# A change to a kernel

A Trainium2 kernel in Tile for eight cores. Each change is traced through the code before it is run; then its result is given, and at the end why.

## The inputs

From the reference program:

~~~python
D_MODEL = 1024
BATCH = 1
SEQ = 2048
DEPTH = 1
CHUNK = 64
GM_BLOCK = 128
GM_HEADS = 4
GM_HEAD_DIM = 128
GM_DIM = GM_HEADS * GM_HEAD_DIM
HG_HEADS = 4
HG_DK = 128
HG_DV = 128
HG_FDIM = HG_HEADS * HG_DK
HG_IDIM = HG_HEADS * HG_DV
N_BRANCH = 2
D_FF = 2816
CONV_W = 3
EPS = 1e-6
TINY = 1e-30
LB_MAX = 0.999
IN_SIZES = (GM_DIM, GM_DIM, HG_FDIM, HG_FDIM, HG_IDIM, HG_IDIM, N_BRANCH * D_MODEL)
IN_COLS = 2 * GM_DIM + 2 * HG_FDIM + 2 * HG_IDIM + N_BRANCH * D_MODEL
kernel_name = "hybrid_gmlp_hgrn2_convffn_trunk"
_drawn_inputs = setup_float32
def setup_float32(seed: int = 0) -> dict:
    key = jax.random.key(0)
    ks = jax.random.split(key, 20)
    f32 = jnp.float32
    def nrm(k, shape, scale):
        return jax.random.normal(k, shape, f32) * scale
    return {
        "x": nrm(ks[0], (BATCH, SEQ, D_MODEL), 1.0),
        "mix_norm": 1.0 + nrm(ks[1], (DEPTH, D_MODEL), 0.05),
        "w_in": nrm(ks[2], (DEPTH, D_MODEL, IN_COLS), D_MODEL ** -0.5),
        "gm_ln_g": 1.0 + nrm(ks[3], (DEPTH, GM_DIM), 0.05),
        "gm_ln_b": nrm(ks[4], (DEPTH, GM_DIM), 0.02),
        "gm_ws": nrm(ks[5], (DEPTH, GM_HEADS, GM_BLOCK, GM_BLOCK), GM_BLOCK ** -0.5),
        "gm_bs": 1.0 + nrm(ks[6], (DEPTH, GM_HEADS, GM_BLOCK), 0.1),
        "hg_lb_logits": nrm(ks[7], (DEPTH, HG_FDIM), 0.5),
        "hg_norm_g": 1.0 + nrm(ks[8], (DEPTH, HG_DV), 0.05),
        "w_br_gm": nrm(ks[9], (DEPTH, GM_DIM, D_MODEL), GM_DIM ** -0.5),
        "w_br_hg": nrm(ks[10], (DEPTH, HG_IDIM, D_MODEL), HG_IDIM ** -0.5),
        "w_out": nrm(ks[11], (DEPTH, D_MODEL, D_MODEL), D_MODEL ** -0.5),
        "ffn_norm": 1.0 + nrm(ks[12], (DEPTH, D_MODEL), 0.05),
        "w_up": nrm(ks[13], (DEPTH, D_MODEL, 2 * D_FF), D_MODEL ** -0.5),
        "conv_w": nrm(ks[14], (DEPTH, CONV_W, 2 * D_FF), CONV_W ** -0.5),
        "conv_b": nrm(ks[15], (DEPTH, 2 * D_FF), 0.02),
        "w_down": nrm(ks[16], (DEPTH, D_FF, D_MODEL), D_FF ** -0.5),
        "final_norm": 1.0 + nrm(ks[17], (D_MODEL,), 0.05),
    }
def setup_float32(seed=0):
    import zlib
    import numpy as np
    out = dict(_drawn_inputs(seed))
    spreads = {}
    factors = {'gm_ln_g': 4.112,
     'gm_ln_b': 8.0,
     'hg_norm_g': 3.474,
     'conv_b': 4.232,
     'gm_bs': 2.955,
     'ffn_norm': 2.711}
    for name, (base, spread) in spreads.items():
        noise = np.random.default_rng([zlib.crc32(name.encode()), seed]).standard_normal(out[name].shape)
        drawn = base * np.exp(spread * noise) if base else spread * noise
        out[name] = __import__('jax').numpy.asarray(drawn.astype(out[name].dtype))
    for name, factor in factors.items():
        out[name] = (out[name] * factor).astype(out[name].dtype)
    return out
def setup_inputs():
    return {k: jnp.asarray(v).astype(jnp.bfloat16) for k, v in setup_float32(0).items()}
~~~

## The kernel

This version passes the check below.

~~~python
import numpy as np
from concourse import mybir, bass
from concourse.masks import make_identity
from concourse.libnrt import PhysicalAddress, get_dma_mask_from_physical, logical_to_physical_core_id
from concourse.kernels.custom_comms.operand import DstId, remote_transfer
AF = mybir.ActivationFunctionType
OP = mybir.AluOpType
F32 = mybir.dt.float32
BF = mybir.dt.bfloat16
D = 1024
TOK = 256
NH = 4
DFF = 2816
EPS = 1e-6
TINY = 1e-30
ALL = [list(range(8))]
def input_shard_spec():
    return {"x": (None, ("core_a", "core_b", "hbm"), None)}
def _rank_table():
    t = np.zeros((8, 128, 24), np.float32)
    for p in range(8):
        for r in range(8):
            t[p, :, r] = 1.0 if r < p else 0.0
            t[p, :, 8 + r] = 0.0 if r < p else 1.0
            t[p, :, 16 + r] = 1.0 if r == p - 1 else 0.0
    return t.reshape(8, 128 * 24)
def _level_masks():
    m = np.zeros((128, 6, 32), np.int32)
    for p in range(128):
        j = p % 32
        for i in range(32):
            m[p, 0, i] = 1 if i == j else 0
            for li, h in enumerate((1, 2, 4, 8, 16)):
                ok = (j // (2 * h) == i // (2 * h)) and (j // h) % 2 == 0 and (i // h) % 2 == 1
                m[p, 1 + li, i] = 1 if ok else 0
    return m
def kernel(tc, ins, outs):
    nc = tc.nc
    PE, V, S, G = nc.tensor, nc.vector, nc.scalar, nc.gpsimd
    out = outs[0]
    x_d = ins["x"]
    w_in = ins["w_in"][0].rearrange("(k p) c -> p k c", p=128)
    w_up = ins["w_up"][0].rearrange("(k p) c -> p k c", p=128)
    w_down = ins["w_down"][0].rearrange("(k p) c -> p k c", p=128)
    w_gm = ins["w_br_gm"][0].rearrange("(k p) c -> p k c", p=128)
    w_hg = ins["w_br_hg"][0].rearrange("(k p) c -> p k c", p=128)
    w_o = ins["w_out"][0].rearrange("(k p) c -> p k c", p=128)
    from contextlib import ExitStack
    ET = mybir.EngineType
    with ExitStack() as es:
        cp = es.enter_context(tc.tile_pool(name="const", bufs=1))
        pp = es.enter_context(tc.tile_pool(name="persist", bufs=1))
        sm_ = es.enter_context(tc.tile_pool(name="small", bufs=8))
        wp = es.enter_context(tc.tile_pool(name="wts", bufs=8))
        ps = es.enter_context(tc.tile_pool(name="psum", bufs=2, space=bass.MemoryType.PSUM))
        es1 = ExitStack()
        sp = es1.enter_context(tc.tile_pool(name="act", bufs=1))
        tp = es1.enter_context(tc.tile_pool(name="tmp", bufs=2))
        ms = ExitStack()
        ms.enter_context(tc.manual_schedule(engines={ET.PE, ET.Activation, ET.DVE, ET.Pool, ET.SP}))
        side = [0]
        def pa4(shape, dt, name):
            return ps.tile(shape, dt, name=name, tag="a", bufs=4)
        def pbc(shape, dt, name):
            side[0] ^= 1
            return ps.tile(shape, dt, name=name, tag="bc"[side[0]])
        def wtile(src):
            t = wp.tile([128, src.shape[1], src.shape[2]], BF, name="w", tag="w")
            nc.sync.dma_start(out=t[:], in_=src)
            return t
        def wgrp(w, c0, n=512):
            return wtile(w[:, :, c0:c0 + n])
        xs = sp.tile([128, 2, D], BF, name="xs")
        nc.sync.dma_start(out=xs[:, 0, :], in_=x_d[0, 0:128, :])
        stg = cp.tile([44, 9, 128], BF, name="stg")
        S.dma_start(out=stg[0:8, 4, :], in_=ins["mix_norm"][0].rearrange("(k p) -> k p", p=128))
        nc.sync.dma_start(out=xs[:, 1, :], in_=x_d[0, 128:256, :])
        wfh = []
        for i in range(2):
            t = sp.tile([128, 8, 256], BF, name=f"wf{i}")
            nc.sync.dma_start(out=t[:], in_=w_in[:, :, 1536 + 256 * i:1792 + 256 * i])
            wfh.append(t)
        wsn = cp.tile([128, 4, 128], BF, name="wsn")
        nc.sync.dma_start(out=wsn[:], in_=ins["gm_ws"][0].rearrange("h i j -> i h j"))
        nc.sync.dma_start(out=stg[0:4, 7, :], in_=ins["gm_ln_g"][0].rearrange("(h p) -> h p", p=128))
        nc.sync.dma_start(out=stg[0:4, 8, :], in_=ins["gm_ln_b"][0].rearrange("(h p) -> h p", p=128))
        nc.sync.dma_start(out=stg[:, 0:3, :], in_=ins["conv_w"][0].rearrange("t (c p) -> c t p", p=128))
        nc.sync.dma_start(out=stg[:, 3, :], in_=ins["conv_b"][0].rearrange("(c p) -> c p", p=128))
        nc.sync.dma_start(out=stg[0:8, 5, :], in_=ins["ffn_norm"][0].rearrange("(k p) -> k p", p=128))
        nc.sync.dma_start(out=stg[0:1, 6, :], in_=ins["hg_norm_g"][:, :])
        wq = wgrp(w_in, 1024)
        wi = wgrp(w_in, 2048)
        wog = wgrp(w_in, 2560)
        wgt = [wgrp(w_in, 3072)]
        mk = cp.tile([128, 6, 32], mybir.dt.int32, name="mk")
        mtab = nc.inline_tensor(_level_masks(), name="level_masks")
        nc.sync.dma_start(out=mk[:], in_=mtab[:, :, :])
        pid = nc.sync.partition_id()
        rt = cp.tile([128, 24], F32, name="rt")
        rtab = nc.inline_tensor(_rank_table(), name="rank_table")
        nc.sync.dma_start(out=rt[:], in_=rtab[bass.ds(pid, 1), :].rearrange("o (p c) -> (o p) c", p=128))
        bs = cp.tile([128, NH, 128], BF, name="bs")
        nc.sync.dma_start(out=bs[:], in_=ins["gm_bs"][0].partition_broadcast(128))
        warm = cp.tile([128, 512], BF, name="warm")
        V.memset(warm[:], 0.0)
        ident = cp.tile([128, 128], BF, name="ident")
        make_identity(nc, ident[:])
        onesq = cp.tile([128, 128], BF, name="onesq")
        V.memset(onesq[:], 1.0)
        mhalf = cp.tile([128, 8], F32, name="mhalf")
        V.memset(mhalf[:], -0.5)
        zer = cp.tile([128, TOK], F32, name="zer")
        V.memset(zer[:], 0.0)
        bs256 = sp.tile([128, NH, TOK], F32, name="bs256", tag="C4")
        V.memset(bs256[:, :, TOK - 1:TOK], 1.0)
        AS = sp.tile([128, 8, 32], BF, name="AS")
        V.memset(AS[:], 0.0)
        pwm = pa4([128, 512], F32, "pwm")
        for i in range(8):
            PE.matmul(pwm[:], lhsT=warm[:, 0:128], rhs=warm[:], start=True, stop=True)
        g1f = cp.tile([128, 8], F32, name="g1f")
        pg = pa4([128, 8], BF, "pg")
        PE.transpose(pg[:], stg[0:8, 4, :], ident[0:8, 0:8])
        st_all = sp.tile([128, 8, 520], BF, name="st_all", tag="big1")
        hal_all = sp.tile([128, 8, 16], BF, name="hal_all")
        ccx = ExitStack()
        cc = ccx.enter_context(tc.collective(replica_groups=ALL, shared_outs=[st_all[:], hal_all[:]], sems=2))
        def rpow(ss, n):
            rr = sm_.tile([128, n], F32, name="rr", tag="rr", bufs=8)
            G.tensor_tensor(rr[:], ss, mhalf[:, 0:n], OP.pow)
            return rr
        def stat(name):
            return sm_.tile([128, 1], F32, name=name, tag="ss", bufs=16)
        def transp(src, tags):
            pts = [ps.tile([128, 5 - 2 * i, 128], BF, name="pt", tag=tags[i]) for i in range(2)]
            for kt in range(8):
                PE.transpose(pts[kt // 5][:, kt % 5, :], src[:, kt * 128:(kt + 1) * 128], ident[:])
            return pts
        def evac_T(pts, dst, g):
            for k0, k1 in ((0, 2), (2, 5)):
                V.tensor_tensor(dst[:, k0:k1, :], pts[0][:, k0:k1, :], g[:, k0:k1].unsqueeze(2).broadcast_to([128, k1 - k0, 128]), OP.mult)
            for kk in range(3):
                S.activation(dst[:, 5 + kk, :], pts[1][:, kk, :], AF.Copy, scale=g[:, 5 + kk:6 + kk])
        KORD = (0, 1, 5, 2, 3, 4, 6, 7)
        hT = sp.tile([128, 8, TOK], BF, name="hT", tag="B4")
        xn = sp.tile([128, 2, D], BF, name="xn", tag="A4")
        Bp = sp.tile([128, NH, TOK], F32, name="Bp")
        AT = sp.tile([128, NH, 2, 128], BF, name="AT")
        def xstat(b):
            sA, sB = stat("sA"), stat("sB")
            junk = tp.tile([128, 512], BF, name="junk", tag="junk", bufs=4)
            S.activation(junk[:], xs[:, b, 0:512], AF.Square, accum_out=sA[:])
            junk = tp.tile([128, 512], BF, name="junk", tag="junk", bufs=4)
            V.scalar_tensor_tensor(junk[:], xs[:, b, 512:D], 1.0, xs[:, b, 512:D], OP.mult, OP.mult, accum_out=sB[:])
            V.tensor_scalar(sB[:], sB[:], 1.0 / D, EPS, OP.mult, OP.add)
            return sA, sB
        def xrstd(sA, sB):
            t = stat("t")
            V.tensor_scalar(t[:], sA[:], 1.0 / D, sB[:], OP.mult, OP.add)
            return rpow(t[:], 1)
        def busy(n):
            for i in range(n):
                PE.matmul(pwm[:], lhsT=warm[:, 0:128], rhs=warm[:], start=True, stop=True)
        cst = cp.tile([128, 4 * 44 + 17], F32, name="cst")
        wsT = cp.tile([128, 4, 128], BF, name="wsT")
        g2f = cst[:, 176:184]
        gvf = cst[:, 184:188]
        bvf = cst[:, 188:192]
        gnf = cst[:, 192:193]
        def cwf(t, c):
            return cst[:, t * 44 + c:t * 44 + c + 1]
        st0 = xstat(0)
        r0 = xrstd(*st0)
        st1 = xstat(1)
        for hf in range(2):
            V.tensor_scalar(xn[:, 0, hf * 512:(hf + 1) * 512], xs[:, 0, hf * 512:(hf + 1) * 512], r0[:], None, OP.mult)
        r1 = xrstd(*st1)
        V.tensor_copy(g1f[:], pg[:])
        busy(2)
        pts = transp(xn[:, 0, :], "bc")
        evac_T(pts, hT[:, :, 0:128], g1f)
        busy(1)
        G.tensor_tensor(xn[:, 1, 0:512], xs[:, 1, 0:512], r1[:].broadcast_to([128, 512]), OP.mult)
        V.tensor_scalar(xn[:, 1, 512:D], xs[:, 1, 512:D], r1[:], None, OP.mult)
        G.memset(Bp[:], 1.0)
        G.memset(AT[:], 0.0)
        def mmT(dst, w, c, rhs, nk=8, order=None):
            order = order or range(nk)
            for i, kt in enumerate(order):
                PE.matmul(dst, lhsT=w[:, kt, c * 128:(c + 1) * 128], rhs=rhs(kt), start=i == 0, stop=i == nk - 1)
        def unit_T(w, pr):
            p = pa4([128, 2, TOK], F32, "pp")
            for c in range(2):
                mmT(p[:, c, :], w, pr * 2 + c, lambda kt: hT[:, kt, :])
            return p
        def unit_N(w, b):
            p = pa4([128, 512], F32, "pn")
            for kt in range(8):
                PE.matmul(p[:], lhsT=hT[:, kt, b * 128:(b + 1) * 128], rhs=w[:, kt, :], start=kt == 0, stop=kt == 7)
            return p
        fg = sp.tile([128, NH, TOK], F32, name="fg")
        kk_ = sp.tile([128, NH, TOK], F32, name="kk", tag="D4")
        kb = sp.tile([128, NH, TOK], BF, name="kb", tag="E2")
        pf = [pa4([128, 2, TOK], F32, "pp") for _ in range(2)]
        def fmm(pr, c, b):
            mmT(pf[pr][:, c, b * 128:(b + 1) * 128], wfh[pr], c, lambda kt: hT[:, kt, b * 128:(b + 1) * 128], order=KORD)
        fmm(0, 0, 0)
        pts = transp(xn[:, 1, :], "bc")
        evac_T(pts, hT[:, :, 128:256], g1f)
        fmm(0, 1, 0)
        fmm(1, 0, 0)
        fmm(1, 1, 0)
        for pr in range(2):
            for c in range(2):
                fmm(pr, c, 1)
        pc = pbc([128, 4 * 44 + 18], BF, "pc")
        for t in range(4):
            PE.transpose(pc[:, t * 44:(t + 1) * 44], stg[:, t, :], ident[0:44, 0:44])
        PE.transpose(pc[:, 176:184], stg[0:8, 5, :], ident[0:8, 0:8])
        PE.transpose(pc[:, 184:188], stg[0:4, 7, :], ident[0:4, 0:4])
        PE.transpose(pc[:, 188:192], stg[0:4, 8, :], ident[0:4, 0:4])
        PE.transpose(pc[:, 192:193], stg[0:1, 6, :], ident[0:1, 0:1])
        ptw = pbc([128, 4, 128], BF, "ptw")
        for h in range(4):
            PE.transpose(ptw[:, h, :], wsn[:, h, :], ident[:])
        for pr in range(2):
            p = pf[pr]
            hp = slice(2 * pr, 2 * pr + 2)
            S.activation(fg[:, hp, :], p[:], AF.Sigmoid)
            S.activation(kk_[:, hp, :], p[:], AF.Sigmoid, scale=-1.0)
            V.tensor_scalar(fg[:, hp, :], fg[:, hp, :], TINY, None, OP.max)
            for h in (2 * pr, 2 * pr + 1):
                V.tensor_tensor_scan(out=bs256[:, h, 0:TOK - 1][:, ::-1], data0=fg[:, h, 1:TOK][:, ::-1],
                                     data1=zer[:, 0:TOK - 1], initial=1.0, op0=OP.mult, op1=OP.max)
            V.tensor_tensor(kb[:, hp, :], kk_[:, hp, :], bs256[:, hp, :], OP.mult)
        S.activation(wsT[:], ptw[:], AF.Copy)
        S.activation(cst[:], pc[:, 0:193], AF.Copy)
        G.memset(wsT[64:128, :, 0:64], 0.0)
        st_mine = sp.tile([128, 520], BF, name="st_mine")
        V.tensor_tensor(st_mine[:, 512:520].bitcast(F32), bs256[:, :, 0], fg[:, :, 0], OP.mult)
        qq = sp.tile([128, NH, TOK], F32, name="qq", tag="ya")
        Mq = tp.tile([128, NH, TOK], BF, name="Mq", tag="M", bufs=5)
        Mk = tp.tile([128, NH, TOK], BF, name="Mk", tag="M", bufs=5)
        S.activation(Mk[:], kk_[:], AF.Copy)
        for pr in range(2):
            p = unit_T(wq, pr)
            sg = tp.tile([128, 2, TOK], F32, name="sg", tag="sg")
            S.activation(sg[:], p[:], AF.Sigmoid)
            V.tensor_tensor(qq[:, 2 * pr:2 * pr + 2, :], sg[:], p[:], OP.mult)
        Fp = fg
        ATf = AT[:].rearrange("p h b i -> p (h b) i")
        AX = sp.tile([128, NH, 128], BF, name="AX")
        def lv(t, h):
            return t[:].rearrange("p h t -> p (h t)").rearrange("p (n two s) -> p n two s", two=2, s=h)
        Ms = {}
        def lvl_vec(li, fill=None):
            hs = 1 << li
            n = NH * TOK // (2 * hs)
            M = tp.tile([128, NH, TOK], BF, name="M", tag="M", bufs=5)
            Ms[li] = M
            if hs == 1:
                S.activation(lv(M, hs)[:, :, 0, :], lv(kk_, hs)[:, :, 0, :], AF.Copy)
            else:
                G.tensor_tensor(lv(M, hs)[:, :, 0, :], lv(kk_, hs)[:, :, 0, :], lv(Bp, hs)[:, :, 0, :], OP.mult)
            if hs < 128:
                G.tensor_tensor(lv(Bp, hs)[:, :, 0, :], lv(Bp, hs)[:, :, 0, :],
                                lv(Fp, hs)[:, :, 1, hs - 1:hs].broadcast_to([128, n, hs]), OP.mult)
            V.tensor_tensor(lv(M, hs)[:, :, 1, :], lv(qq, hs)[:, :, 1, :], lv(Fp, hs)[:, :, 1, :], OP.mult)
            if fill is not None:
                fill()
            V.tensor_tensor(lv(Fp, hs)[:, :, 1, :], lv(Fp, hs)[:, :, 1, :],
                            lv(Fp, hs)[:, :, 0, hs - 1:hs].broadcast_to([128, n, hs]), OP.mult)
        pls = {}
        def lvl_small(key, mk_s, mk_m):
            p = pbc([128, 8, 32], F32, "psm")
            pls[key] = p
            for h in range(NH):
                for b in range(2):
                    for s in range(4):
                        t0 = b * 128 + s * 32
                        PE.matmul(p[s * 32:(s + 1) * 32, h * 2 + b, :], lhsT=mk_s[:, h, t0:t0 + 32], rhs=mk_m[:, h, t0:t0 + 32],
                                  start=True, stop=True, tile_position=(0, s * 32))
        def lvl_sel(key):
            V.copy_predicated(AS[:], mk[:, key:key + 1, :].broadcast_to([128, 8, 32]), pls.pop(key)[:])
        def lvl_big(li):
            M = Ms[li]
            if li == 5:
                p = pbc([128, 8, 32], F32, "p32")
                for h in range(NH):
                    for b in range(2):
                        for s in (0, 2):
                            t0 = b * 128 + s * 32
                            PE.matmul(p[s * 32:(s + 1) * 32, h * 2 + b, :], lhsT=M[:, h, t0:t0 + 32], rhs=M[:, h, t0 + 32:t0 + 64],
                                      start=True, stop=True, tile_position=(0, s * 32))
                for s in (0, 2):
                    S.activation(ATf[s * 32:(s + 1) * 32, :, (s + 1) * 32:(s + 2) * 32], p[s * 32:(s + 1) * 32, :, :], AF.Copy)
            elif li == 6:
                p = pbc([128, 8, 64], F32, "p64")
                for h in range(NH):
                    for b in range(2):
                        t0 = b * 128
                        PE.matmul(p[0:64, h * 2 + b, :], lhsT=M[:, h, t0:t0 + 64], rhs=M[:, h, t0 + 64:t0 + 128], start=True, stop=True)
                S.activation(ATf[0:64, :, 64:128], p[0:64, :, :], AF.Copy)
            else:
                p = pbc([128, NH, 128], F32, "p128")
                for h in range(NH):
                    PE.matmul(p[:, h, :], lhsT=M[:, h, 0:128], rhs=M[:, h, 128:256], start=True, stop=True)
                S.activation(AX[:], p[:], AF.Copy)
        cb = cp.tile([128, NH, 128], F32, name="cb")
        prs = pbc([128, NH, 128], F32, "prs")
        PE.matmul(prs[:], lhsT=onesq[:], rhs=wsT[:], start=True, stop=True)
        def mixbias():
            for h in range(NH):
                V.scalar_tensor_tensor(cb[:, h, :], prs[:, h, :], bvf[:, h:h + 1], bs[:, h, :], OP.mult, OP.add)
        gts = sp.tile([128, 16, TOK], BF, name="gts", tag="big2")
        def gate(u):
            p = unit_T(wgt[u // 2], u % 2)
            S.activation(gts[:, 2 * u:2 * u + 2, :], p[:], AF.Sigmoid)
        vv = sp.tile([128, 2, 512], BF, name="vv")
        kbT = sp.tile([128, NH, 2, 128], BF, name="kbT", tag="F2")
        og = sp.tile([128, 2, 512], BF, name="og")
        def ogate(b):
            p = unit_N(wog, b)
            sg = tp.tile([128, 512], F32, name="sg", tag="sg")
            S.activation(sg[:], p[:], AF.Sigmoid)
            def mul():
                V.tensor_tensor(og[:, b, :], sg[:], p[:], OP.mult)
            return mul
        S.activation(Mq[:], qq[:], AF.Copy)
        pk = pbc([128, NH, 2, 128], BF, "pk")
        for h in range(NH):
            for b in range(2):
                PE.transpose(pk[:, h, b, :], kb[:, h, b * 128:(b + 1) * 128], ident[:])
        lvl_vec(0, lambda: V.tensor_copy(kbT[:], pk[:]))
        for b in range(2):
            p = unit_N(wi, b)
            S.activation(vv[:, b, :], p[:], AF.Copy)
        lvl_vec(1, mixbias)
        og0 = ogate(0)
        pS = pbc([128, NH, 128], F32, "pS")
        for h in range(NH):
            for b in range(2):
                PE.matmul(pS[:, h, :], lhsT=kbT[:, h, b, :], rhs=vv[:, b, h * 128:(h + 1) * 128], start=b == 0, stop=b == 1)
        S.activation(st_mine[:, 0:512], pS[:].rearrange("p h e -> p (h e)"), AF.Copy)
        lvl_small(0, Mk, Mq)
        lvl_small(1, Ms[0], Ms[0])
        lvl_vec(2, og0)
        n = cc.remote_dma_broadcast_einops(st_all[:], st_mine[:], remote_sem=cc.sems[0], repeat="R p f -> S p R f")
        gsync = cp.tile([1, 8], BF, name="gsync")
        nc.sync.dma_start(out=gsync[:], in_=st_mine[0:1, 0:8])
        wgt.append(wgrp(w_in, 3584))
        wgt.append(wgrp(w_in, 4096))
        wgt.append(wgrp(w_in, 4608))
        wv = wgrp(w_in, 512)
        wu = wgrp(w_in, 0)
        wgm = wtile(w_gm)
        whg = wtile(w_hg)
        wo = [wgrp(w_o, 0), wgrp(w_o, 512)]
        lvl_sel(0)
        og1 = ogate(1)
        lvl_small(2, Ms[1], Ms[1])
        lvl_vec(3, og1)
        lvl_sel(1)
        gate(0)
        lvl_small(3, Ms[2], Ms[2])
        lvl_sel(2)
        lvl_vec(4)
        gate(1)
        lvl_small(4, Ms[3], Ms[3])
        lvl_sel(3)
        dall = sp.tile([128, 8, 4], F32, name="dall")
        cw = sp.tile([128, 7, 4], F32, name="cw")
        Sf = sp.tile([128, NH, 128], F32, name="Sf")
        Sb = sp.tile([128, NH, 128], BF, name="Sb")
        def fold(r):
            for h in range(NH):
                if r == 0:
                    V.tensor_scalar(Sf[:, h, :], st_all[:, 0, h * 128:(h + 1) * 128], cw[:, 0, h:h + 1], None, OP.mult)
                else:
                    V.scalar_tensor_tensor((Sb if r == 6 else Sf)[:, h, :], st_all[:, r, h * 128:(h + 1) * 128], cw[:, r, h:h + 1],
                                           Sf[:, h, :], OP.mult, OP.add)
        def state_w():
            cc.wait_inc(cc.sems[0], n, acquire=[st_all[:]])
            V.tensor_tensor(dall[:], st_all[:, :, 512:520].bitcast(F32), rt[:, 0:8].unsqueeze(2).broadcast_to([128, 8, 4]), OP.mult)
            V.memset(cw[:, 6, :], 1.0)
            V.tensor_tensor(dall[:], dall[:], rt[:, 8:16].unsqueeze(2).broadcast_to([128, 8, 4]), OP.add)
            for h in range(NH):
                V.tensor_tensor_scan(out=cw[:, 0:6, h][:, ::-1], data0=dall[:, 1:7, h][:, ::-1],
                                     data1=zer[:, 0:6], initial=1.0, op0=OP.mult, op1=OP.max)
            V.tensor_tensor(cw[:], cw[:], rt[:, 0:7].unsqueeze(2).broadcast_to([128, 7, 4]), OP.mult)
        lvl_vec(5)
        gate(2)
        lvl_small(5, Ms[4], Ms[4])
        lvl_vec(6, state_w)
        lvl_sel(4)
        gate(3)
        lvl_big(5)
        lvl_vec(7, lambda: fold(0))
        lvl_sel(5)
        for q in range(4):
            V.tensor_copy(ATf[q * 32:(q + 1) * 32, :, q * 32:(q + 1) * 32], AS[q * 32:(q + 1) * 32, :, :])
        gate(4)
        lvl_big(6)
        E = sp.tile([128, NH, TOK], BF, name="E", tag="E2")
        V.tensor_tensor(E[:], qq[:], Fp[:], OP.mult)
        gate(5)
        lvl_big(7)
        for r in range(1, 7):
            fold(r)
        gate(6)
        gate(7)
        vln = sp.tile([128, 2, 512], BF, name="vln")
        ug = sp.tile([128, NH, TOK], BF, name="ug", tag="G2")
        ub = sp.tile([128, NH, TOK], BF, name="ub")
        bT = sp.tile([128, NH, TOK], BF, name="bT", tag="F2")
        aT = sp.tile([128, NH, TOK], BF, name="aT", tag="H2")
        vst = {}
        def vmm(b):
            p = unit_N(wv, b)
            ge = tp.tile([128, 512], F32, name="ge", tag="ge")
            S.activation(ge[:], p[:], AF.Gelu)
            vst[b] = ge
        def vstat(b):
            ge = vst[b]
            st6 = tp.tile([128, 6], F32, name="st6", tag="st6")
            V.bn_stats(st6[:], ge[:])
            mv = tp.tile([128, 2], F32, name="mv", tag="mv")
            V.bn_aggr(mv[:], st6[:])
            V.tensor_scalar(mv[:, 1:2], mv[:, 1:2], EPS, None, OP.add)
            vst[b] = (ge, mv, rpow(mv[:, 1:2], 1))
        def vnorm(b):
            ge, mv, rs = vst[b]
            V.tensor_scalar(vln[:, b, :], ge[:], mv[:, 0:1], rs[:], OP.subtract, OP.mult)
        def ugelu(pr):
            p = unit_T(wu, pr)
            S.activation(ug[:, 2 * pr:2 * pr + 2, :], p[:], AF.Gelu)
            for h in (2 * pr, 2 * pr + 1):
                G.tensor_tensor(ub[:, h, :].rearrange("p (b i) -> p b i", b=2), ug[:, h, :].rearrange("p (b i) -> p b i", b=2),
                                cb[:, h:h + 1, :].broadcast_to([128, 2, 128]), OP.mult)
        hgo = {}
        def hg_out(b):
            po = pbc([128, NH, 128], F32, "po")
            for h in range(NH):
                hs_ = slice(h * 128, (h + 1) * 128)
                PE.matmul(po[:, h, :], lhsT=AT[:, h, b, :], rhs=vv[:, b, hs_], start=True, stop=False)
                if b == 1:
                    PE.matmul(po[:, h, :], lhsT=AX[:, h, :], rhs=vv[:, 0, hs_], start=False, stop=False)
                PE.matmul(po[:, h, :], lhsT=E[:, h, b * 128:(b + 1) * 128], rhs=Sb[:, h, :], start=False, stop=True)
            m4 = tp.tile([128, NH], F32, name="m4", tag="m4")
            for h in range(NH):
                sq = tp.tile([128, 128], BF, name="sq", tag="sq", bufs=2)
                S.activation(sq[:], po[:, h, :], AF.Square, accum_out=m4[:, h:h + 1])
            V.tensor_scalar(m4[:], m4[:], 1.0 / 128.0, EPS, OP.mult, OP.add)
            hgo[b] = (po, rpow(m4[:], NH))
        def hg_norm(b):
            po, rm = hgo[b]
            bn = tp.tile([128, NH, 128], BF, name="bn", tag="bn")
            for h in range(NH):
                V.scalar_tensor_tensor(bn[:, h, :], po[:, h, :], rm[:, h:h + 1], og[:, b, h * 128:(h + 1) * 128], OP.mult, OP.mult)
            hgo[b] = bn
        def hg_T(b):
            bn = hgo[b]
            pt2 = pbc([128, NH, 128], BF, "pt2")
            for h in range(NH):
                PE.transpose(pt2[:, h, :], bn[:, h, :], ident[:])
            V.tensor_scalar(bT[:, :, b * 128:(b + 1) * 128], pt2[:], gnf, None, OP.mult)
        hg_out(0)
        vmm(0)
        hg_out(1)
        hg_norm(0)
        vstat(0)
        vmm(1)
        hg_T(0)
        hg_norm(1)
        vstat(1)
        ugelu(0)
        hg_T(1)
        vnorm(0)
        vnorm(1)
        ugelu(1)
        dmy = sm_.tile([128, 1], F32, name="dmy", tag="dmy", bufs=1)
        S.activation(dmy[:], mhalf[:, 0:1], AF.Silu)
        for h in range(NH):
            pm = (pa4 if h < 2 else pbc)([128, TOK], F32, "pm")
            for b in range(2):
                PE.matmul(pm[:, b * 128:(b + 1) * 128], lhsT=vln[:, b, h * 128:(h + 1) * 128], rhs=wsT[:, h, :], start=True, stop=True)
            V.scalar_tensor_tensor(aT[:, h, :], pm[:], gvf[:, h:h + 1], ug[:, h, :], OP.mult, OP.mult)
        yT = sp.tile([128, 8, TOK], BF, name="yT", tag="C4")
        ya = sp.tile([128, 8, TOK], BF, name="ya", tag="ya")
        for c in range(8):
            pb = pa4([128, TOK], F32, "pb")
            mmT(pb[:], whg, c, lambda kt: bT[:, kt, :], nk=4)
            V.tensor_tensor(ya[:, c, :], pb[:], gts[:, 8 + c, :], OP.mult)
            if c >= 4:
                V.tensor_tensor(aT[:, c - 4, :], aT[:, c - 4, :], ub[:, c - 4, :], OP.add)
        for c in range(8):
            pa = pa4([128, TOK], F32, "pa")
            mmT(pa[:], wgm, c, lambda kt: aT[:, kt, :], nk=4)
            t2 = tp.tile([128, TOK], BF, name="t2", tag="t2", bufs=3)
            V.tensor_tensor(t2[:], pa[:], gts[:, c, :], OP.mult)
            (G if c % 2 == 0 else V).tensor_tensor(yT[:, c, :], ya[:, c, :], t2[:], OP.add)
        wup = {}
        def load_up(c4):
            n = 512 if c4 < 5 else 256
            wup[c4] = (wgrp(w_up, c4 * 512, n), wgrp(w_up, DFF + c4 * 512, n))
        load_up(0)
        wdt = [pp.tile([128, 4, D], BF, name="wd0")]
        def load_down(c4):
            n = 4 if c4 < 5 else 2
            nc.sync.dma_start(out=wdt[c4][:], in_=w_down[:, c4 * 4:c4 * 4 + n, :])
        load_down(0)
        load_up(1)
        load_up(2)
        xm = pp.tile([128, 2, D], F32, name="xm")
        h2n = sp.tile([128, 2, D], BF, name="h2n", tag="D4")
        h2T = pp.tile([128, 8, 2 + TOK], BF, name="h2T")
        halo = sp.tile([128, 16], BF, name="halo")
        wst = {}
        def wout(b, c0, n):
            p = pa4([128, n], F32, "pw")
            for kt in range(8):
                PE.matmul(p[:], lhsT=yT[:, kt, b * 128:(b + 1) * 128], rhs=wo[c0 // 512][:, kt, c0 % 512:c0 % 512 + n],
                          start=kt == 0, stop=kt == 7)
            def add():
                V.tensor_tensor(xm[:, b, c0:c0 + n], p[:], xs[:, b, c0:c0 + n], OP.add)
            return add
        def wsq(b, c0, n):
            junk = tp.tile([128, 512], BF, name="junk", tag="junk", bufs=4)
            s, t = stat("s"), stat("t")
            S.activation(junk[:, 0:n], xm[:, b, c0:c0 + n], AF.Square, accum_out=s[:])
            V.tensor_scalar(t[:], s[:], 1.0 / D, wst[b][:] if b in wst else EPS, OP.mult, OP.add)
            wst[b] = t
        def wnorm(b):
            rr = rpow(wst[b][:], 1)
            V.tensor_scalar(h2n[:, b, 0:640], xm[:, b, 0:640], rr[:], None, OP.mult)
            S.activation(h2n[:, b, 640:D], xm[:, b, 640:D], AF.Copy, scale=rr[:])
        wout(1, 0, 512)()
        wsq(1, 0, 512)
        wout(1, 512, 512)()
        wsq(1, 512, 512)
        wnorm(1)
        wout(0, 0, 512)()
        nh = []
        def send_halo():
            V.tensor_copy(halo[:].rearrange("p (k t) -> p k t", t=2), h2T[:, :, TOK:TOK + 2])
            nh.append(cc.remote_dma_broadcast_einops(hal_all[:], halo[:], remote_sem=cc.sems[1], repeat="R p f -> S p R f"))
        add = wout(0, 512, 256)
        p1 = transp(h2n[:, 1, :], "bb")
        evac_T(p1, h2T[:, :, 130:258], g2f)
        add()
        wsq(0, 0, 512)
        add = wout(0, 768, 256)
        send_halo()
        wsq(0, 512, 256)
        add()
        wsq(0, 768, 256)
        wnorm(0)
        NPRE = 3
        zt = [0]
        def ztile():
            zt[0] = (zt[0] + 1) % 3
            if zt[0] == 0:
                return ps.tile([128, 2 + TOK], F32, name="pz", tag="c")
            return pa4([128, 2 + TOK], F32, "pz")
        pre = {}
        for c in range(NPRE):
            pre[c] = []
            for k in range(2):
                p = ztile()
                pre[c].append(p)
                mmT(p[:, 130:258], wup[0][k], c, lambda kt: h2T[:, kt, 130:258])
        pts0 = transp(h2n[:, 0, :], "bb")
        cc.wait_inc(cc.sems[1], nh[0], acquire=[hal_all[:]])
        hsel = sp.tile([128, 8, 16], F32, name="hsel")
        V.tensor_tensor(hsel[:], hal_all[:], rt[:, 16:24].unsqueeze(2).broadcast_to([128, 8, 16]), OP.mult)
        hred = sp.tile([128, 16], F32, name="hred")
        V.tensor_reduce(hred[:], hsel[:].rearrange("p r c -> p c r"), mybir.AxisListType.X, OP.add)
        V.tensor_copy(h2T[:, :, 0:2], hred[:].rearrange("p (k t) -> p k t", t=2))
        evac_T(pts0, h2T[:, :, 2:130], g2f)
        ccx.close()
        es1.close()
        p2 = es.enter_context(tc.tile_pool(name="ffn", bufs=1, reuse_waits="tile"))
        t2p = es.enter_context(tc.tile_pool(name="ffntmp", bufs=4, reuse_waits="tile"))
        actT = p2.tile([128, 22, TOK], BF, name="actT")
        wdt += [p2.tile([128, 4 if i < 5 else 2, D], BF, name=f"wd{i}") for i in range(1, 6)]
        fo = [p2.tile([128, D], BF, name=f"fo{b}") for b in range(2)]
        fn = p2.tile([128, D], BF, name="fn")
        xf = []
        oall = [p2.tile([128, 8, D], BF, name=f"oall{b}") for b in range(2)]
        acc0 = [ps.tile([128, 512], F32, name="acc", tag="b") for _ in range(2)]
        def conv(c, p):
            t = t2p.tile([128, TOK], F32, name="cz", tag="cz", bufs=6)
            S.activation(t[:], p[:, 2:2 + TOK], AF.Identity, bias=cwf(3, c), scale=cwf(2, c))
            V.scalar_tensor_tensor(t[:], p[:, 1:1 + TOK], cwf(1, c), t[:], OP.mult, OP.add)
            V.scalar_tensor_tensor(t[:], p[:, 0:TOK], cwf(0, c), t[:], OP.mult, OP.add)
            return t
        def down(dst, b, kt, c0, n):
            PE.matmul(dst, lhsT=actT[:, kt, b * 128:(b + 1) * 128], rhs=wdt[kt // 4][:, kt % 4, c0:c0 + n],
                      start=kt == 0, stop=kt == 21)
        for i in range(2):
            nc.sync.dma_start(out=gsync[:], in_=halo[0:1, 0:8])
        for c in range(22):
            c4, j = divmod(c, 4)
            if j == 0 and c4 < 5:
                load_down(c4 + 1)
                if 2 < c4 + 2 < 6:
                    load_up(c4 + 2)
            if c < NPRE:
                for k in range(2):
                    mmT(pre[c][k][:, 2:130], wup[0][k], c, lambda kt: h2T[:, kt, 2:130], order=KORD)
                for k in range(2):
                    mmT(pre[c][k][:, 0:2], wup[0][k], c, lambda kt: h2T[:, kt, 0:2])
                pz = pre[c]
            else:
                pz = []
                for k in range(2):
                    p = ztile()
                    mmT(p[:], wup[c4][k], j, lambda kt: h2T[:, kt, :])
                    pz.append(p)
            tg = conv(c, pz[0])
            tv = conv(22 + c, pz[1])
            sg = t2p.tile([128, TOK], BF, name="sgf", tag="sgf", bufs=3)
            S.activation(sg[:], tg[:], AF.Silu)
            G.tensor_tensor(actT[:, c, :], sg[:], tv[:], OP.mult)
            if c >= 3:
                for hf in range(2):
                    down(acc0[hf][:], 0, c - 3, hf * 512, 512)
        nc.sync.dma_start(out=fn[:], in_=ins["final_norm"][:].partition_broadcast(128))
        for b in range(2):
            xf.append(p2.tile([128, D], F32, name=f"xf{b}"))
        S.activation(stat("warm")[:], onesq[:, 0:1], AF.Sqrt)
        def fin_add(b, pr, src, c0, n):
            sl = slice(c0, c0 + n)
            V.tensor_tensor(xm[pr, b, sl], src, xm[pr, b, sl], OP.add)
            V.tensor_tensor(xf[b][pr, sl], xm[pr, b, sl], fn[pr, sl], OP.mult)
        def fin_sq(b, pr, c0, n, prev):
            junk = t2p.tile([128, 512], BF, name="junk", tag="junk", bufs=2)
            s, t = stat("s"), stat("t")
            S.activation(junk[pr, 0:n], xm[pr, b, c0:c0 + n], AF.Square, accum_out=s[pr, :])
            V.tensor_scalar(t[pr, :], s[pr, :], 1.0 / D, EPS if prev is None else prev[pr, :], OP.mult, OP.add)
            return t
        def fin_scale(b, pr, t):
            sq_ = stat("sq_")
            S.activation(sq_[pr, :], t[pr, :], AF.Sqrt)
            rr = stat("rr_")
            V.reciprocal(rr[pr, :], sq_[pr, :])
            for c0, c1 in ((0, 384), (384, 640)):
                V.tensor_scalar(fo[b][pr, c0:c1], xf[b][pr, c0:c1], rr[pr, :], None, OP.mult)
            S.activation(fo[b][pr, 640:D], xf[b][pr, 640:D], AF.Copy, scale=rr[pr, :])
        def down_T(p, t0, q, i):
            d0 = (2 * q + i) * 128
            for kt in range(22):
                PE.matmul(p[:, i, :], lhsT=wdt[kt // 4][:, kt % 4, d0:d0 + 128], rhs=actT[:, kt, t0:t0 + 64],
                          start=kt == 0, stop=kt == 21)
        def back(yb, pr):
            p = ps.tile([128, 256], BF, name="pz", tag="c")
            for i in range(2):
                PE.transpose(p[pr, i * 128:(i + 1) * 128], yb[:, i, :], ident[:], tile_position=(0, pr.start))
            return p
        for kt in (19, 20):
            for hf in range(2):
                down(acc0[hf][:], 0, kt, hf * 512, 512)
        lo, hi, al = slice(0, 64), slice(64, 128), slice(0, 128)
        parts = [(lo, 128, q) for q in range(4)] + [(hi, 192, q) for q in range(4)]
        ybs, tt, ta = {}, {0: None, 64: None}, None
        def turn(i):
            pr, t0, q = parts[i]
            p = back(ybs[i], pr)
            fin_add(1, pr, p[pr, :], q * 256, 256)
        def stats(i):
            pr, t0, q = parts[i]
            tt[pr.start] = fin_sq(1, pr, q * 256, 256, tt[pr.start])
            if q == 3:
                fin_scale(1, pr, tt[pr.start])
        for i, (pr, t0, q) in enumerate(parts):
            p = pa4([128, 2, 64], F32, "py")
            down_T(p, t0, q, 0)
            if i == 0:
                for hf in range(2):
                    down(acc0[hf][:], 0, 21, hf * 512, 512)
                    fin_add(0, al, acc0[hf][:], hf * 512, 512)
                ta = fin_sq(0, al, 0, 512, None)
            if i > 0:
                turn(i - 1)
            down_T(p, t0, q, 1)
            yb = t2p.tile([128, 2, 64], BF, name="yb", tag="yb", bufs=3)
            S.activation(yb[:], p[:], AF.Copy)
            ybs[i] = yb
            if i == 0:
                ta = fin_sq(0, al, 512, 512, ta)
            if i == 1:
                fin_scale(0, al, ta)
            if i > 0:
                stats(i - 1)
        turn(7)
        stats(7)
        ms.close()
        pieces = [(0, al, 0, 640), (0, al, 640, 384), (1, lo, 0, D), (1, hi, 0, 384), (1, hi, 384, 640)]
        ov = out.rearrange("o (r b p) d -> p (o r) b d", r=8, b=2)
        with tc.collective(replica_groups=ALL, shared_outs=[o[:] for o in oall], sems=5) as c2:
            for arm in tc.SwitchCoreId([ET.Pool, ET.SP, ET.Activation], n=256):
                lg = int(arm.logical)
                rank = lg % 8
                base = lg - rank
                root = PhysicalAddress.from_phys(logical_to_physical_core_id(base, arm.node_id_4, trn_type="TRN2"))
                def mask_from(r):
                    return get_dma_mask_from_physical(
                        logical_to_physical_core_id(base + r, arm.node_id_4, trn_type="TRN2"), root.phys)
                total = sum(bin(mask_from(r)).count("1") for r in range(1, 8))
                if rank == 0:
                    c2.wait_entry_barrier(synchronizes=[o[:] for o in oall])
                    for i, (b, pr, c0, n) in enumerate(pieces):
                        sl = slice(c0, c0 + n)
                        if i < 3:
                            nc.sync.dma_start(out=ov[pr, 0, b, sl], in_=fo[b][pr, sl])
                        c2.wait_inc(c2.sems[i], total, acquire=[oall[b][pr, :, sl]])
                        nc.sync.dma_start(out=ov[pr, 1:8, b, sl], in_=oall[b][pr, 1:8, sl])
                    S.dma_start(out=ov[hi, 0, 1, :], in_=fo[1][hi, :])
                    continue
                for i, (b, pr, c0, n) in enumerate(pieces):
                    sl = slice(c0, c0 + n)
                    c2.remote_dma_fused([remote_transfer(
                        dst_ids=[DstId(rid=root.rid, pnc=root.pnc)], dma_engine_mask=mask_from(rank),
                        remote_sem=c2.sems[i].sem, src=fo[b][pr, sl], dst=oall[b][pr, rank, sl])])
~~~

## The check

Each version is built for the chip and then run in the instruction-level simulator with its race detector on. The run must end, and the outputs must be finite and agree with the reference within bounds. A version can fail by a data race, a semaphore race, a deadlock, NaN or inf, wrong values, a read of memory that it has not written, or a refusal by the build. The simulator fills memory that was never written with NaN and refuses most reads of bytes that still belong to an earlier tile. Tile gives a tile its slot at its first write; tiles of one tag take their slots in the order in which the code first writes them, while other ready work may be reordered; a deadlock over slots is found when the kernel is built. The race detector takes semaphore waits and drains, with what follows from them, as order. Queue order serves between TensorE's matmuls and transposes, except in the row-tile case below; on another engine it does not order a compute instruction's write after an earlier compute instruction's read, whatever the distance. It also counts as data races, when nothing orders them, two engines on one PSUM bank and 32-partition quadrant, reads included; two matmuls from different row tiles of one tiling mode into one bank and quadrant; and two Pool instructions in which different Q7 cores both read or both write the same 16 partitions, the cores being counted from each operand's start partition. A wait on an engine's compute instruction covers its earlier compute instructions. Most reads of SBUF or PSUM bytes last written under another tensor's name are refused, padding included.

## Change 1, to the kernel above

~~~diff
--- before.py
+++ after.py
@@ -109,6 +109,8 @@
         V.memset(onesq[:], 1.0)
         mhalf = cp.tile([128, 8], F32, name="mhalf")
         V.memset(mhalf[:], -0.5)
+        epst = cp.tile([128, 1], F32, name="epst")
+        V.memset(epst[:], EPS)
         zer = cp.tile([128, TOK], F32, name="zer")
         V.memset(zer[:], 0.0)
         bs256 = sp.tile([128, NH, TOK], F32, name="bs256", tag="C4")
@@ -130,7 +132,12 @@
             G.tensor_tensor(rr[:], ss, mhalf[:, 0:n], OP.pow)
             return rr
         def stat(name):
-            return sm_.tile([128, 1], F32, name=name, tag="ss", bufs=16)
+            return sm_.tile([128, 1], F32, name=name, tag="ss", bufs=24)
+        def rsq(s_, prev, pr=slice(0, 128)):
+            q, r = stat("q"), stat("r")
+            S.activation(q[pr, :], s_[pr, :], AF.Sqrt, bias=prev[pr, :], scale=1.0 / D)
+            V.reciprocal(r[pr, :], q[pr, :])
+            return r
         def transp(src, tags):
             pts = [ps.tile([128, 5 - 2 * i, 128], BF, name="pt", tag=tags[i]) for i in range(2)]
             for kt in range(8):
@@ -146,18 +153,16 @@
         xn = sp.tile([128, 2, D], BF, name="xn", tag="A4")
         Bp = sp.tile([128, NH, TOK], F32, name="Bp")
         AT = sp.tile([128, NH, 2, 128], BF, name="AT")
-        def xstat(b):
+        def xstat(b, n):
             sA, sB = stat("sA"), stat("sB")
-            junk = tp.tile([128, 512], BF, name="junk", tag="junk", bufs=4)
-            S.activation(junk[:], xs[:, b, 0:512], AF.Square, accum_out=sA[:])
-            junk = tp.tile([128, 512], BF, name="junk", tag="junk", bufs=4)
-            V.scalar_tensor_tensor(junk[:], xs[:, b, 512:D], 1.0, xs[:, b, 512:D], OP.mult, OP.mult, accum_out=sB[:])
-            V.tensor_scalar(sB[:], sB[:], 1.0 / D, EPS, OP.mult, OP.add)
-            return sA, sB
-        def xrstd(sA, sB):
-            t = stat("t")
-            V.tensor_scalar(t[:], sA[:], 1.0 / D, sB[:], OP.mult, OP.add)
-            return rpow(t[:], 1)
+            junk = tp.tile([128, D], BF, name="junkx", tag="junkx", bufs=2)
+            S.activation(junk[:, 0:n], xs[:, b, 0:n], AF.Square, accum_out=sA[:])
+            if n < D:
+                V.scalar_tensor_tensor(junk[:, n:D], xs[:, b, n:D], 1.0, xs[:, b, n:D], OP.mult, OP.mult, accum_out=sB[:])
+                V.tensor_scalar(sB[:], sB[:], 1.0 / D, EPS, OP.mult, OP.add)
+            else:
+                sB = epst
+            return rsq(sA, sB)
         def busy(n):
             for i in range(n):
                 PE.matmul(pwm[:], lhsT=warm[:, 0:128], rhs=warm[:], start=True, stop=True)
@@ -169,19 +174,17 @@
         gnf = cst[:, 192:193]
         def cwf(t, c):
             return cst[:, t * 44 + c:t * 44 + c + 1]
-        st0 = xstat(0)
-        r0 = xrstd(*st0)
-        st1 = xstat(1)
-        for hf in range(2):
-            V.tensor_scalar(xn[:, 0, hf * 512:(hf + 1) * 512], xs[:, 0, hf * 512:(hf + 1) * 512], r0[:], None, OP.mult)
-        r1 = xrstd(*st1)
+        r0 = xstat(0, 576)
+        for c0, c1 in ((0, 384), (384, 1024)):
+            V.tensor_scalar(xn[:, 0, c0:c1], xs[:, 0, c0:c1], r0[:], None, OP.mult)
         V.tensor_copy(g1f[:], pg[:])
-        busy(2)
+        r1 = xstat(1, D)
+        busy(1)
         pts = transp(xn[:, 0, :], "bc")
         evac_T(pts, hT[:, :, 0:128], g1f)
         busy(1)
-        G.tensor_tensor(xn[:, 1, 0:512], xs[:, 1, 0:512], r1[:].broadcast_to([128, 512]), OP.mult)
-        V.tensor_scalar(xn[:, 1, 512:D], xs[:, 1, 512:D], r1[:], None, OP.mult)
+        for c0, c1 in ((0, 384), (384, 1024)):
+            V.tensor_scalar(xn[:, 1, c0:c1], xs[:, 1, c0:c1], r1[:], None, OP.mult)
         G.memset(Bp[:], 1.0)
         G.memset(AT[:], 0.0)
         def mmT(dst, w, c, rhs, nk=8, order=None):
@@ -207,6 +210,7 @@
         fmm(0, 0, 0)
         pts = transp(xn[:, 1, :], "bc")
         evac_T(pts, hT[:, :, 128:256], g1f)
+        S.activation(stat("warm")[:], mhalf[:, 0:1], AF.Sigmoid)
         fmm(0, 1, 0)
         fmm(1, 0, 0)
         fmm(1, 1, 0)
@@ -478,8 +482,7 @@
         vnorm(0)
         vnorm(1)
         ugelu(1)
-        dmy = sm_.tile([128, 1], F32, name="dmy", tag="dmy", bufs=1)
-        S.activation(dmy[:], mhalf[:, 0:1], AF.Silu)
+        S.activation(stat("warm")[:], epst[:], AF.Sqrt)
         for h in range(NH):
             pm = (pa4 if h < 2 else pbc)([128, TOK], F32, "pm")
             for b in range(2):
@@ -510,29 +513,40 @@
             nc.sync.dma_start(out=wdt[c4][:], in_=w_down[:, c4 * 4:c4 * 4 + n, :])
         load_down(0)
         load_up(1)
-        load_up(2)
+        up2a = wgrp(w_up, 1024)
         xm = pp.tile([128, 2, D], F32, name="xm")
         h2n = sp.tile([128, 2, D], BF, name="h2n", tag="D4")
         h2T = pp.tile([128, 8, 2 + TOK], BF, name="h2T")
         halo = sp.tile([128, 16], BF, name="halo")
         wst = {}
-        def wout(b, c0, n):
+        def wout(b, c0, n, last=False):
             p = pa4([128, n], F32, "pw")
+            if last:
+                PE.matmul(p[:], lhsT=ident[:], rhs=xs[:, b, c0:c0 + n], start=True, stop=False)
             for kt in range(8):
                 PE.matmul(p[:], lhsT=yT[:, kt, b * 128:(b + 1) * 128], rhs=wo[c0 // 512][:, kt, c0 % 512:c0 % 512 + n],
-                          start=kt == 0, stop=kt == 7)
+                          start=kt == 0 and not last, stop=kt == 7)
+            if last:
+                return p
             def add():
                 V.tensor_tensor(xm[:, b, c0:c0 + n], p[:], xs[:, b, c0:c0 + n], OP.add)
             return add
-        def wsq(b, c0, n):
-            junk = tp.tile([128, 512], BF, name="junk", tag="junk", bufs=4)
-            s, t = stat("s"), stat("t")
-            S.activation(junk[:, 0:n], xm[:, b, c0:c0 + n], AF.Square, accum_out=s[:])
-            V.tensor_scalar(t[:], s[:], 1.0 / D, wst[b][:] if b in wst else EPS, OP.mult, OP.add)
-            wst[b] = t
+        def wsq(b, c0, n, src=None):
+            junk = tp.tile([128, 512], BF, name="junk", tag="junk", bufs=2)
+            s = stat("s")
+            S.activation(junk[:, 0:n], xm[:, b, c0:c0 + n] if src is None else src, AF.Square, accum_out=s[:])
+            if c0 + n < D:
+                t = stat("t")
+                V.tensor_scalar(t[:], s[:], 1.0 / D, wst[b][:] if b in wst else EPS, OP.mult, OP.add)
+                wst[b] = t
+            else:
+                if src is not None:
+                    V.tensor_copy(xm[:, b, c0:c0 + n], src)
+                wst[b] = rsq(s, wst[b])
         def wnorm(b):
-            rr = rpow(wst[b][:], 1)
-            V.tensor_scalar(h2n[:, b, 0:640], xm[:, b, 0:640], rr[:], None, OP.mult)
+            rr = wst[b]
+            for c0, c1 in ((0, 384), (384, 640)):
+                V.tensor_scalar(h2n[:, b, c0:c1], xm[:, b, c0:c1], rr[:], None, OP.mult)
             S.activation(h2n[:, b, 640:D], xm[:, b, 640:D], AF.Copy, scale=rr[:])
         wout(1, 0, 512)()
         wsq(1, 0, 512)
@@ -549,11 +563,10 @@
         evac_T(p1, h2T[:, :, 130:258], g2f)
         add()
         wsq(0, 0, 512)
-        add = wout(0, 768, 256)
+        pl = wout(0, 768, 256, True)
         send_halo()
         wsq(0, 512, 256)
-        add()
-        wsq(0, 768, 256)
+        wsq(0, 768, 256, pl[:])
         wnorm(0)
         NPRE = 3
         zt = [0]
@@ -570,13 +583,14 @@
                 pre[c].append(p)
                 mmT(p[:, 130:258], wup[0][k], c, lambda kt: h2T[:, kt, 130:258])
         pts0 = transp(h2n[:, 0, :], "bb")
+        evac_T(pts0, h2T[:, :, 2:130], g2f)
+        S.activation(stat("warm")[:], epst[:], AF.Silu)
         cc.wait_inc(cc.sems[1], nh[0], acquire=[hal_all[:]])
         hsel = sp.tile([128, 8, 16], F32, name="hsel")
         V.tensor_tensor(hsel[:], hal_all[:], rt[:, 16:24].unsqueeze(2).broadcast_to([128, 8, 16]), OP.mult)
         hred = sp.tile([128, 16], F32, name="hred")
         V.tensor_reduce(hred[:], hsel[:].rearrange("p r c -> p c r"), mybir.AxisListType.X, OP.add)
         V.tensor_copy(h2T[:, :, 0:2], hred[:].rearrange("p (k t) -> p k t", t=2))
-        evac_T(pts0, h2T[:, :, 2:130], g2f)
         ccx.close()
         es1.close()
         p2 = es.enter_context(tc.tile_pool(name="ffn", bufs=1, reuse_waits="tile"))
@@ -599,6 +613,7 @@
                       start=kt == 0, stop=kt == 21)
         for i in range(2):
             nc.sync.dma_start(out=gsync[:], in_=halo[0:1, 0:8])
+        wup[2] = (up2a, wgrp(w_up, DFF + 1024))
         for c in range(22):
             c4, j = divmod(c, 4)
             if j == 0 and c4 < 5:
@@ -633,20 +648,22 @@
             sl = slice(c0, c0 + n)
             V.tensor_tensor(xm[pr, b, sl], src, xm[pr, b, sl], OP.add)
             V.tensor_tensor(xf[b][pr, sl], xm[pr, b, sl], fn[pr, sl], OP.mult)
-        def fin_sq(b, pr, c0, n, prev):
+        def fin_sq(b, pr, c0, n, prev, src=None):
             junk = t2p.tile([128, 512], BF, name="junk", tag="junk", bufs=2)
-            s, t = stat("s"), stat("t")
-            S.activation(junk[pr, 0:n], xm[pr, b, c0:c0 + n], AF.Square, accum_out=s[pr, :])
-            V.tensor_scalar(t[pr, :], s[pr, :], 1.0 / D, EPS if prev is None else prev[pr, :], OP.mult, OP.add)
-            return t
-        def fin_scale(b, pr, t):
-            sq_ = stat("sq_")
-            S.activation(sq_[pr, :], t[pr, :], AF.Sqrt)
-            rr = stat("rr_")
-            V.reciprocal(rr[pr, :], sq_[pr, :])
+            s = stat("s")
+            S.activation(junk[pr, 0:n], xm[pr, b, c0:c0 + n] if src is None else src, AF.Square, accum_out=s[pr, :])
+            if c0 + n < D:
+                t = stat("t")
+                V.tensor_scalar(t[pr, :], s[pr, :], 1.0 / D, EPS if prev is None else prev[pr, :], OP.mult, OP.add)
+                return t
+            return rsq(s, prev, pr)
+        def fin_scale(b, pr, rr):
             for c0, c1 in ((0, 384), (384, 640)):
                 V.tensor_scalar(fo[b][pr, c0:c1], xf[b][pr, c0:c1], rr[pr, :], None, OP.mult)
             S.activation(fo[b][pr, 640:D], xf[b][pr, 640:D], AF.Copy, scale=rr[pr, :])
+        xhl = p2.tile([128, 2, 256], BF, name="xhl")
+        G.tensor_copy(xhl[:, 0, :], xm[:, 1, 768:D])
+        G.tensor_tensor(xhl[:, 1, :], xm[:, 1, 768:D], xhl[:, 0, :], OP.subtract)
         def down_T(p, t0, q, i):
             d0 = (2 * q + i) * 128
             for kt in range(22):
@@ -692,12 +709,19 @@
                 fin_scale(0, al, ta)
             if i > 0:
                 stats(i - 1)
-        turn(7)
-        stats(7)
+        p = ps.tile([128, 256], F32, name="pz", tag="c")
+        for i in range(2):
+            PE.matmul(p[hi, :], lhsT=ident[:, 64:128], rhs=xhl[:, i, :], start=i == 0, stop=False, tile_position=(0, 64))
+        for i in range(2):
+            PE.matmul(p[hi, i * 128:(i + 1) * 128], lhsT=ybs[7][:, i, :], rhs=ident[:], start=False, stop=i == 1,
+                      tile_position=(0, 64))
+        rr = fin_sq(1, hi, 768, 256, tt[64], p[hi, :])
+        V.tensor_tensor(xf[1][hi, 768:D], p[hi, :], fn[hi, 768:D], OP.mult)
+        fin_scale(1, hi, rr)
         ms.close()
-        pieces = [(0, al, 0, 640), (0, al, 640, 384), (1, lo, 0, D), (1, hi, 0, 384), (1, hi, 384, 640)]
+        pieces = [(0, al, 0, 640), (0, al, 640, 384), (1, lo, 0, D), (1, hi, 0, 384), (1, hi, 384, 384), (1, hi, 768, 256)]
         ov = out.rearrange("o (r b p) d -> p (o r) b d", r=8, b=2)
-        with tc.collective(replica_groups=ALL, shared_outs=[o[:] for o in oall], sems=5) as c2:
+        with tc.collective(replica_groups=ALL, shared_outs=[o[:] for o in oall], sems=6) as c2:
             for arm in tc.SwitchCoreId([ET.Pool, ET.SP, ET.Activation], n=256):
                 lg = int(arm.logical)
                 rank = lg % 8
~~~

### Trace

1. The hunks in order.
 - `epst` [128,1] F32 is added to `cp`, set by `V.memset`.
 - Tag "ss" goes from 16 to 24 slots, and `rsq` does a ScalarE Sqrt with a pointer bias, then a VectorE reciprocal.
 - `xstat(b, n)` replaces the old pair and uses tag "junkx" (2 × 2 KiB).
 - The `xn` scaling is all on VectorE; `busy(2)` becomes `busy(1)`.
 - Three single-element ScalarE activations are added or replaced, and `dmy` goes.
 - `load_up(2)` is split: `up2a` early, its partner after the `gsync` DMAs.
 - `wout(..., True)` adds the residual by an identity matmul; `wsq` may read PSUM and ends in `rsq`; "junk" in `tp` has 2 slots.
 - `evac_T(pts0, ...)` moves ahead of the halo wait.
 - `fin_sq` ends in `rsq`; `xhl` (1 KiB in `p2`) holds a high/low split of `xm`.
 - The last tail part accumulates in a "c" PSUM tile.
 - `pieces` goes from 5 to 6 and `sems` to 6.

2. Space, in bytes per partition. `cp` is about 11,700 and gains 32. `pp` is 8192 + 8192 + 4128 = 20,512. `wp` is 8 × 8192 = 65,536. The small pool was 256 + 512 + 32 and becomes 256 + 768 = 1024. `sp` sums to about 82,660. `tp` was about 26,720; "junk" 4096 becomes 2048 + 4096, giving 28,768. The total is about 210,230, near 210,450 with 32-byte padding. The Trainium skill (SBUF) gives 224 − 16, about 208 KiB. It fits by about 2.5 KiB. The second phase is 95,232 + 1024 in `p2` and 10,496 in `t2p`, near 106,750, below the first phase's 111,430. Space closes, with a thin margin.

3. Is the statistic right? `xstat(0, 576)`: ScalarE squares columns 0:576 into `sA`, VectorE squares 576:1024 into `sB`, and `sB` becomes sB/1024 + EPS. `rsq` gives sqrt(sA/1024 + sB), then its reciprocal. The two writes into `junk` are disjoint columns. `xstat(1, D)` takes `sB = epst`, so the bias is EPS and `sA` covers all 1024. `epst` was written by the memset near the top. The `stat("sB")` made in that call is never written; it gets no slot, since slots come at first write, and nobody reads it. How the builder treats a tile with no access is not printed.

4. Live "ss" tiles: `r0`, `r1`, the `wst` chain and the `tt`/`ta` chains hold only a few at once against 24. The warm tiles have one writer and no reader. `ta` from i=0 is used at i=1, with fewer than ten allocations between. No slot cycle arises.

5. The first transposes: `xn[:,0]` is covered by 0:384 and 384:1024, and `xn[:,1]` by the same two ranges. `g1f` is copied before `evac_T`. `pwm` and `pg` plus the two `pf` tiles still make four "a" slots. All columns are written before `transp` reads them.

6. Weight slots, eight of them. Counting `wq` as 1, `wgm` is 10, `whg` 11, `wo` 12 and 13, chunk 0 of up 14 and 15, chunk 1 16 and 17, `up2a` 18, and its partner 19. Tile 18 takes the slot of `whg` and 19 that of `wgm`, both consumed before. At c=4 `load_up(3)` is 20 and 21, behind `wo`; at c=8 22 and 23, behind 14 and 15, last read at c=3; at c=12 24 and 25, behind 16 and 17, last read at c=7. At c=0 the test `2 < 2` fails, so chunk 2 is not loaded twice. `wup[2]` is set before c=8. No cycle is found.

7. The `wout` residual: `lhsT=ident[:]`, `rhs=xs[:, 0, 768:1024]`, both bf16 in SBUF, start=True. Then kt 0..7 with `start=kt == 0 and not last`, false throughout. The first matmul clears the bank's bits and sets those of the 256 columns, so the rest add. `xs` lives until `es1.close()`. Does the bank collide? ScalarE squares `pl` and VectorE copies it to `xm`; the skill's PSUM page makes two readers on one bank a collision, but Tile orders same-bank accesses of two engines within a tensor. `wnorm(0)` needs `xm[:,0,768:D]`, and `V.tensor_copy(xm[:, b, c0:c0 + n], src)` writes it first.

8. The `wsq` sums: b=1 is 0:512 (t = s/D + EPS), then 512:1024 to `rsq`. b=0 is 0:512, 512:768, then 768:1024 to `rsq`. Each column counts once, EPS once. `wnorm` uses the reciprocal already in `wst[b]`. `pl`'s readers precede the next "a" tiles in code order, so the `ztile` calls do not wait on later work.

9. The moved `evac_T(pts0, ...)` writes `h2T[:, :, 2:130]`. The halo send read 256:258, the pre-matmuls read 130:258, and the halo result goes to 0:2. These ranges are disjoint, and the loop's matmuls over 2:130 and 0:2 come later. Removing it from behind the wait drops no needed order.

10. After `es1.close()`, `gsync` still reads `halo`. Does the larger space shift another tile onto it? `sp` keeps its order and sizes, and growth in `tp` lies in another pool. The added DMA writes `wp`, not `p2`. The loop's `load_down` calls, `actT` and `cz` still come after the `gsync` reads in code order.

11. `xhl`: Pool reads `xm` in SBUF, writes bf16, then subtracts, both from partition 0, so each core meets only its own partitions. Sources are all 128 rows of `xm[:, 1, 768:D]`, written by `wout(1, 512, 512)()`. `turn(3)` later overwrites the low rows; that is a write after a tracked read on another engine, which Tile orders. High plus low parts carry about 16 bits.

12. The tail PSUM group. `ident[:, 64:128]` is K=128, M=64, output `p[hi, :]`, column tile 64; the start partition matches `tile_position=(0, 64)`. i=0 starts and clears quadrants 2 and 3, and i=1 adds. Then `ybs[7][:, 0, :]` with `ident` adds to columns 0:128 and `[:, 1, :]` to 128:256, start=False. The transposed 64-token block lands on rows 64..127, giving residual plus down output.
 Columns 0:128 never see stop=True. The skill's PSUM page says `last_mm` has no observable effect on hardware, so the data is whole there. All matmuls use K=128 from row 0, so no row tiles differ, and TensorE order serves. The accumulator is F32.

13. The readers of that tile: `fin_sq` squares `p[hi, :]` with `tt[64]` from parts 4, 5 and 6 as bias. `xf[1][hi, 768:D]` comes from one PSUM and one SBUF input, legal for VectorE. ScalarE and VectorE again share the bank under Tile's serialisation. `turn(6)` and `stats(6)` run at i=7, so `xf` columns 512:768 exist before `fin_scale`. Part 3 finishes the low rows through `stats(3)`. The removed `turn(7)` and `stats(7)` carried no other wait, and `yb` 7 is still in one of three slots.

14. Output: the high half splits as 0:384, 384:768 and 768:1024, all of 0:D. Six pieces index `c2.sems[0..5]`, with senders and root using the same index, and the root waiting for `total`, the sum of the senders' mask bits. The root's `i < 3` local stores stay on pieces 0 to 2, and the high rows of rank 0 still go by `S.dma_start`. The count closes.

15. Weighing: no certain fault was met. What remains is the 2.5 KiB margin and the unwritten `stat` tile. The riskiest new access is the PSUM sum read by two engines; `start=i == 0` on its first matmul and Tile's same-bank order close it. The forecast is that the version passes.

Verdict before the run: it passes the check (chance of passing: 82 in 100).

### Result

The version passed the check.

## Why change 1 passed

A near version deadlocked:

~~~text
concourse.bass_interp.DeadlockException: Deadlock detected!
Tile pz_1403 (needed by I-1404, InstMatmult from kernel.py::193) is waiting for a slot of tag 'a' of pool 'psum' (bufs=4); all of that tag's slots are held by pw_1340, pz_1367, pz_1376, pz_1394.
If the tiles on a line above must be live at the same time, raise bufs= for their tag or give some of them another tag.
Core 0, ins I-1405, InstMatmult from kernel.py::193 deadlocked waiting for instruction I-1404, InstMatmult from kernel.py::193 to start in instruction I-1405
Core 0, ins I-1406, InstMatmult from kernel.py::193 deadlocked waiting for instruction I-1405, InstMatmult from kernel.py::193 to start in instruction I-1406
[cut]
~~~

From that version to this one:

~~~diff
--- before.py
+++ after.py
@@ -541,10 +541,12 @@
                 wst[b] = t
             else:
+                if src is not None:
+                    V.tensor_copy(xm[:, b, c0:c0 + n], src)
                 wst[b] = rsq(s, wst[b])
-        def wnorm(b, src=None):
+        def wnorm(b):
             rr = wst[b]
-            for c0, c1 in ((0, 384), (384, 768 if src is not None else 640)):
+            for c0, c1 in ((0, 384), (384, 640)):
                 V.tensor_scalar(h2n[:, b, c0:c1], xm[:, b, c0:c1], rr[:], None, OP.mult)
-            S.activation(h2n[:, b, c1:D], xm[:, b, c1:D] if src is None else src, AF.Copy, scale=rr[:])
+            S.activation(h2n[:, b, 640:D], xm[:, b, 640:D], AF.Copy, scale=rr[:])
         wout(1, 0, 512)()
         wsq(1, 0, 512)
@@ -566,5 +568,5 @@
         wsq(0, 512, 256)
         wsq(0, 768, 256, pl[:])
-        wnorm(0, pl[:])
+        wnorm(0)
         NPRE = 3
         zt = [0]
@@ -590,5 +592,4 @@
         V.tensor_reduce(hred[:], hsel[:].rearrange("p r c -> p c r"), mybir.AxisListType.X, OP.add)
         V.tensor_copy(h2T[:, :, 0:2], hred[:].rearrange("p (k t) -> p k t", t=2))
-        V.tensor_copy(xm[:, 0, 768:D], pl[:])
         ccx.close()
         es1.close()
~~~

The place most likely to break is tag "a" (bufs=4) around `pl`. The loop over `NPRE` calls `ztile()` six times: four tiles take "a", two take "c". They stay live until `conv` reads them in the later loop. So all four "a" slots must come free, and `pl`, the last `pw`, must be released first.

Here its only readers are the Square in `wsq` and `V.tensor_copy(xm[:, b, c0:c0 + n], src)`, both coded before the loop and independent of it.

The near version made that copy after the halo work, as `V.tensor_copy(xm[:, 0, 768:D], pl[:])`. The message lists the holders as pw_1340 and three pz tiles, with pz_1403 waiting: the fourth "a" tile of the loop. Its printed part names the slots, not the rest of the cycle. Likely: under `manual_schedule`, the late copy follows `evac_T(pts0, ...)` on VectorE. That needs the `pts0` transposes, which stand behind the waiting matmuls on TensorE.

The deciding rule, that a tile waits while all slots of its tag are held, comes from the message; the slot counts come from the code. The build found the cycle, so nothing reached a chip.

The trace in hindsight. The forecast was right. Step 8 decided it: "`pl`'s readers precede the next "a" tiles in code order". It gave the true reason without counting that four of six `ztile` calls need "a". Step 15 ranked the tail PSUM sum as riskiest instead. The recounts hold: 210,228 bytes, with only `epst` and the small pool counted padded, against about 208 KiB; up-projection tiles 18 and 19 taking the slots of `whg` and `wgm`; six pieces for `sems=6`.

Step 3 left open how the builder treats the unwritten `stat("sB")`, which rested on unseen builder behaviour; the pass settles that and the space margin for this build.

To carry over. When a change makes a PSUM tile's last reader later, count the slots of its tag at the next burst of long-lived tiles, and check that this reader does not stand behind work that needs those tiles.
